# A change to a kernel

A Trainium2 kernel in Tile. Each change is traced through the code before it is run; then its result is given, and at the end why.

## The inputs

From the reference program:

~~~python
D_MODEL = 1024
BATCH = 1
SEQ = 256
DEPTH = 2
N_HEADS = 8
HEAD_DIM = 64
ATTN_WIDTH = N_HEADS * HEAD_DIM
CONV_WIDTH = 512
CONV_K = 31
DILATED_GROUPS = ((128, 1), (512, 4), (2048, 16))
BLK = 128
ROPE_THETA = 10000.0
N_EXPERT_GROUPS = 4
EXPERTS_PER_GROUP = 8
N_EXPERTS = N_EXPERT_GROUPS * EXPERTS_PER_GROUP
EXPERT_FF = 512
TOP_K_IN_GROUP = 2
MOE_BLOCK = 128
PLE_DIM = 256
EPS = 1e-6
NEG_INF = -1e30
W_IN_SPLITS = (ATTN_WIDTH, 2 * ATTN_WIDTH, 3 * ATTN_WIDTH,
               3 * ATTN_WIDTH + CONV_WIDTH, 3 * ATTN_WIDTH + 2 * CONV_WIDTH,
               3 * ATTN_WIDTH + 2 * CONV_WIDTH + D_MODEL)
W_IN_COLS = 3 * ATTN_WIDTH + 2 * CONV_WIDTH + 2 * D_MODEL
DEPTH_2 = 1
D_RNN = 1344
LRU_BLOCKS = 4
LRU_BLOCK_W = D_RNN // LRU_BLOCKS
CONV_W = 4
LRU_C = 8.0
N_HEADS_2 = 16
N_KV_GROUPS = 4
HEADS_PER_GROUP = N_HEADS_2 // N_KV_GROUPS
CMP_BLOCK = 32
CMP_STRIDE = 16
SEL_BLOCK = 64
N_SELECT = 16
WINDOW = 512
PHI_HIDDEN = 256
Q_BLOCK = 32
SEL_FORCED = 1e4
def setup_inputs(seed=0):
    out = dict(first_inputs(seed))
    for name, value in second_inputs(seed + 1).items():
        if name != "x":
            out[name + "_2"] = value
    return out
def setup_inputs(seed=0):
    import zlib
    import numpy as np
    out = dict(_drawn_inputs(seed))
    spreads = {}
    factors = {'b_route_group': 2.852,
     'gate_a_b_2': 8.0,
     'gate_x_b_2': 4.384,
     'phi_k_pe_2': 8.0,
     'phi_v_pe_2': 3.797,
     'q_norm_2': 8.0,
     'kc_norm_2': 8.0,
     'ks_norm_2': 8.0,
     'kw_norm_2': 8.0}
    for name, (base, spread) in spreads.items():
        noise = np.random.default_rng([zlib.crc32(name.encode()), seed]).standard_normal(out[name].shape)
        drawn = base * np.exp(spread * noise) if base else spread * noise
        out[name] = __import__('jax').numpy.asarray(drawn.astype(out[name].dtype))
    for name, factor in factors.items():
        out[name] = (out[name] * factor).astype(out[name].dtype)
    return out
~~~

## The kernel

This version passes the check below. Parts that the changes do not touch are left out, as marked.

~~~python
import math
from contextlib import ExitStack
import numpy as np
import concourse.bass as bass
import concourse.tile as tile
from concourse import mybir
from concourse._compat import with_exitstack
F32 = mybir.dt.float32
F32R = mybir.dt.float32r
I32 = mybir.dt.int32
U32 = mybir.dt.uint32
AF = mybir.ActivationFunctionType
ALU = mybir.AluOpType
AX = mybir.AxisListType
PSUM = bass.MemoryType.PSUM
DRAM = bass.MemoryType.DRAM
P = 128
T = 256
D = 1024
KD = D // P
# ... lines 21 to 25 left out
NE = 32
EF = 512
CAP = 32
NQ = NE // 4
# ... lines 30 to 32 left out
D_RNN = 1344
NX = 11
NH2 = 16
NG = 4
NC_ = 15
BIG = 1e30
MR_BUFS = 15
WP, WQ = 4, 3
NACC = 4
RING0, RING1 = 15, 20
SPLIT, SPLIT1 = "DP", "PD"
KR = 2
NG1 = 2
NY = 1
# ... lines 47 to 53 stand in the diff
C_COLS = 1408 + 64
FLEN = 512
def _consts():
    c = np.zeros((P, C_COLS), np.float32)
    c[:, C_ID:C_ID + P] = np.eye(P)
    c[:, C_J:C_J + P] = np.eye(P)[::-1]
    inv = np.power(np.float32(10000.0), -np.arange(0, HD, 2, dtype=np.float32) / np.float32(HD)).astype(np.float32)
    ang = np.arange(T, dtype=np.float32)[None, :] * inv[:, None]
    c[:, C_COS:C_COS + T] = np.tile(np.cos(ang), (4, 1))
    c[:, C_SIN:C_SIN + T] = np.tile(np.sin(ang), (4, 1))
    def lnmult(q, k):
        d = q[:, None] - k[None, :]
        cnt = (d <= 128) * 1 + ((d % 4 == 0) & (d <= 512)) + ((d % 16 == 0) & (d <= 2048))
        cnt = np.where(d >= 0, cnt, 0)
        return np.where(cnt > 0, 8.0 * np.log(np.maximum(cnt, 1)), -8.0 * BIG)
    c[:, C_MASK:C_MASK + P] = lnmult(np.arange(P), np.arange(P))
    c[:, C_MASK + P:C_MASK + 3 * P] = lnmult(P + np.arange(P), np.arange(T))
    i = np.arange(P)
    c[:, C_TRI:C_TRI + P] = (i[:, None] < i[None, :])
    c[:, C_ONE:C_ONE + P] = 1.0
    c[:, C_IOTA:C_IOTA + 64] = np.arange(64)[None, :]
    return c
def _buckets():
    c = np.zeros((33, FLEN), np.float32)
    dist = 255 - np.arange(FLEN)
    dd = np.maximum(dist, 0)
    df = np.maximum(dd.astype(np.float32), np.float32(1.0))
    large = 16 + (np.log(df / np.float32(16)) / np.float32(math.log(8.0)) * np.float32(16)).astype(np.int32)
    large = np.minimum(large, 31)
    b = np.where(dd < 16, dd, large)
    b = np.where(dist < 0, 32, b)
    c[b, np.arange(FLEN)] = 1.0
    return c
VEC, RV, NV = {}, {}, {}
BIGW = ["x", "p", "w_in", "w_attn_out", "w_conv_out", "w_out", "w_route_group", "w_route_expert", "b_route_group",
        "b_route_expert", "w_exp_gate", "w_exp_up", "w_exp_down", "w_ple_proj", "w_ple_gate", "norm_final",
        "w_in_2", "gate_a_w_2", "gate_x_w_2", "phi_k_w1_2", "phi_k_w2_2", "phi_v_w1_2", "phi_v_w2_2", "rel_bias_2",
        "proj_a_2", "proj_b_2", "w_out_2", "w_mlp_in_2", "w_mlp_out_2"]
def host_arrays(inp):
    out = {k: inp[k] for k in BIGW}
    out["consts"] = _consts()
    out["buck"] = _buckets()
    def cols(reg, items, p):
        got, n = [], 0
        for key, v in items:
            m = np.ascontiguousarray(v).reshape(-1, p).T
            reg[key] = n
            n += m.shape[1]
            got.append(m)
        return np.ascontiguousarray(np.concatenate(got, 1))
    it = []
# ... lines 105 to 110 stand in the diff
    it.append((("norm_mlp_2", 0), inp["norm_mlp_2"][0]))
    out["vec"] = cols(VEC, it, P)
    out["rv"] = cols(RV, [(nm, inp[nm][0]) for nm in ("gate_a_b_2", "gate_x_b_2", "lru_lambda_2")], RW)
    it = [(nm, np.concatenate([inp[nm][0]] * 2)) for nm in ("q_norm_2", "ks_norm_2", "kw_norm_2", "kc_norm_2")]
    it += [(nm, inp[nm][0]) for nm in ("phi_k_pe_2", "phi_v_pe_2")]
    it += [(nm, np.pad(inp[nm][0].reshape(-1, D_RNN), ((0, 0), (0, NX * P - D_RNN)))) for nm in ("conv_w_2", "conv_b_2")]
    out["nv"] = cols(NV, it, P)
    return out
class Kern:
    def __init__(self, ctx, tc, a, out):
        self.tc, self.nc, self.a, self.out, self.ctx = tc, tc.nc, a, out, ctx
        self.uid = 0
        self.nlo = 0
        self.split_by = SPLIT
        ec = ctx.enter_context
        self.cp = ec(tc.tile_pool(name="cp", bufs=1))
        self.wp = ec(tc.tile_pool(name="wp", bufs=WP))
        self.wq = ec(tc.tile_pool(name="wq", bufs=WQ))
        self.sm = ec(tc.tile_pool(name="sm", bufs=2))
        self.acc = ec(tc.tile_pool(name="acc", bufs=NACC, space=PSUM))
        self.aux = ec(tc.tile_pool(name="aux", bufs=8 - NACC, space=PSUM))
        self.hp = ec(tc.tile_pool(name="hp", bufs=3))
        self.loads, self.gates = [], ()
        self.dr = ec(tc.tile_pool(name="dr", bufs=1, space=DRAM))
    def n(self, s="t"):
        self.uid += 1
        return f"{s}_{self.uid}"
    def ps(self, pool=None):
        return (pool or self.acc).tile([P, 512], F32, tag="ps", name=self.n("ps"))
    def h8(self, dt=F32):
        return self.hp.tile([P, 2 * D], dt, tag="h8", name=self.n("h8"))
    def new_hT(self, get=None):
        self.hT = [(get or self.h8)(F32R).rearrange("p (k t) -> p k t", k=KD) for _ in range(2)]
    def new_hn(self):
        self.hn = self.h8().rearrange("p (t d) -> p t d", t=2)
    def slot(self, dt=F32):
        return self.mr.tile([P, 2 * D], dt, tag="mw", name=self.n("mw"))
    def held(self, dt=F32):
        t = self.slot(dt)
        self.nc.gpsimd.memset(t[:, 0:1].bitcast(F32), 0.0)
        return t
    def mm(self, out, lhsT, rhs, start, stop):
        return self.nc.tensor.matmul(out, lhsT, rhs, start=start, stop=stop)
# ... lines 154 to 158 left out
    def split(self, hi, lo, src):
        self.nc.scalar.copy(hi, src)
        self.nc.vector.tensor_tensor(lo, src, hi.bitcast(F32), op=ALU.subtract)
    def wload(self, src, kp, nk, ncol, perm=None, p0=0):
        nc = self.nc
        raw = self.wp.tile([P, 1024], F32, tag="raw", name=self.n("raw"))
        ps = slice(p0, p0 + kp)
        v = raw[ps, :nk * ncol].rearrange("p (k n) -> p k n", k=nk)
        if isinstance(src, list):
            h = kp // len(src)
            for i, sr in enumerate(src):
                nc.sync.dma_start(v[i * h:(i + 1) * h], sr)
        elif isinstance(src, tuple):
            w = ncol // len(src)
            for i, sr in enumerate(src):
                nc.sync.dma_start(v[:, :, i * w:(i + 1) * w], sr)
        else:
# ... lines 176 to 182 stand in the diff
            hv, lv = hi[ps, :nk * ncol], lo[ps, :nk * ncol]
            nc.scalar.copy(hv, raw[ps, :nk * ncol])
            self.sub(lv, raw[ps, :nk * ncol], hv)
        else:
            f = lambda t: t[:, :nk * ncol].rearrange("p (k s h j) -> p k s h j", k=nk, s=2, h=4)
            g = v.rearrange("p k (h s j) -> p k s h j", h=4, s=2)
            for s in range(2):
                nc.scalar.copy(f(hi)[:, :, s], g[:, :, s])
                self.sub(f(lo)[:, :, s], g[:, :, s], f(hi)[:, :, s])
        r = "p (k n) -> p k n"
        return (hi[ps, :nk * ncol].rearrange(r, k=nk), lo[ps, :nk * ncol].rearrange(r, k=nk))
    def wsrc(self, w, c0, ncol, kp, r0, nk):
        return w[r0:r0 + kp * nk, c0:c0 + ncol].rearrange("(k p) n -> p k n", p=kp)
    def ws(self, w, c0, ncol, M, act, sink, kp=P, nkp=4, perm=None, nk=None, src=None, tail=0):
        nk = nk or w.shape[0] // kp
        nc_ = ncol // M
        ps = self.ps()
        pv = ps[:M, :nc_ * T].rearrange("p (c t) -> p c t", c=nc_)
        parts = [(k0, min(nkp, nk - k0)) for k0 in range(0, nk, nkp)] + [(nk, 1)] * (tail > 0)
        for k0, n_k in parts:
            if k0 == nk:
                wv = self.wload(self.wsrc(w, c0, ncol, tail, nk * kp, 1), tail, 1, ncol, p0=P - tail)
            elif src is None:
                wv = self.wload(self.wsrc(w, c0, ncol, kp, k0 * kp, n_k), kp, n_k, ncol, perm)
            else:
                wv = self.wload(src(k0, n_k), kp, n_k, ncol, perm)
            last = k0 == parts[-1][0]
            for c in range(nc_):
                for n, (i, j) in enumerate(((0, 0), (0, 1), (1, 0))):
                    for k in range(n_k):
                        kk = k0 + k
                        self.mm(pv[:, c], wv[i][:, k, c * M:(c + 1) * M], act(j, kk), c == 0 and kk == 0 and n == 0,
                                last and c == nc_ - 1 and k == n_k - 1 and n == 2)
        sink(c0 // ncol, pv)
    def as_(self, w, c0, ncol, act, sink, nkp=2):
        nk = w.shape[0] // P
        pss = [self.ps() for _ in range(2)]
        for k0 in range(0, nk, nkp):
            wv = self.wload(self.wsrc(w, c0, ncol, P, k0 * P, nkp), P, nkp, ncol)
            for tt in range(2):
                for k in range(nkp):
                    kk = k0 + k
                    for n, (j, i) in enumerate(((0, 0), (0, 1), (1, 0))):
                        self.mm(pss[tt][:, :ncol], act(j, kk)[:, tt * P:(tt + 1) * P], wv[i][:, k, :],
                                kk == 0 and n == 0, kk == nk - 1 and n == 2)
        for tt in range(2):
# ... lines 229 to 234 left out
    def sq_part(self, i, src, c0, cw, tag="ss", vector=False):
# ... lines 236 to 238 left out
        for tt in range(2):
            junk = self.sm.tile([P, 512], F32, tag="junk", bufs=1, name=self.n("junk"))
            xs, acc = src[:, tt, c0:c0 + cw], self.ss[:, i, tt:tt + 1]
            if vector:
                nc.vector.tensor_tensor_reduce(out=junk[:, :cw], in0=xs, in1=xs, scale=1.0, scalar=0.0, op0=ALU.mult, op1=ALU.add, accum_out=acc)
            else:
                nc.scalar.activation(junk[:, :cw], xs, AF.Square, accum_out=acc)
    def ssq(self, n):
# ... lines 247 to 250 left out
        self.rstd(r, self.ss[:, 0], 1.0 / D, 2)
        return r
    def row(self, r):
        nc = self.nc
        dg = self.sm.tile([P, 512], F32, tag="junk", bufs=1, name=self.n("dg"))
        ps = self.ps(self.aux)
        for tt in range(2):
            nc.vector.tensor_scalar_mul(dg[:, tt * P:(tt + 1) * P], self.ident, r[:, tt:tt + 1])
            self.mm(ps[:, tt * P:(tt + 1) * P], self.ones, dg[:, tt * P:(tt + 1) * P], True, True)
        return ps
    def row_sb(self, r):
        rb = self.sm.tile([P, T], F32, tag="rB", bufs=1, name=self.n("rB"))
        self.nc.scalar.copy(rb, self.row(r)[:, :T])
# ... lines 264 to 271 stand in the diff
            ps = self.ps(self.aux)
            if plus is not None:
                parts = [(j, tt) for j in range(2) for tt in range(2)]
                for n in range(2):
                    for j, tt in parts:
                        w = plus[:, tt, j * P:(j + 1) * P] if n else src[:, tt, kds[j] * P:(kds[j] + 1) * P]
                        self.mm(ps[:, j * T + tt * P:j * T + (tt + 1) * P], w, self.ident, n == 0 and j + tt == 0, n == 1 and j + tt == 2)
            for j, kd in enumerate(kds if plus is None else ()):
                for tt in range(2):
                    self.turned = nc.tensor.transpose(ps[:, j * T + tt * P:j * T + (tt + 1) * P], src[:, tt, kd * P:(kd + 1) * P], self.ident)
            for j, kd in enumerate(kds):
                pj, g = ps[:, j * T:(j + 1) * T], self.vec[:, gcol + kd:gcol + kd + 1]
                if dst is not None:
                    if j == 0:
                        nc.vector.tensor_scalar_mul(dst[:, kd, :], pj, g)
                    else:
                        nc.scalar.activation(dst[:, kd, :], pj, AF.Copy, scale=g)
                else:
                    nc.scalar.activation(self.hT[0][:, kd, :], pj, AF.Copy, scale=g)
                    nc.vector.scalar_tensor_tensor(self.hT[1][:, kd, :], pj, g, self.hT[0][:, kd, :].bitcast(F32),
                                                   op0=ALU.mult, op1=ALU.subtract)
    def setup(self):
        nc, a, cp = self.nc, self.a, self.cp
        self.x = cp.tile([P, 2, D], F32, name="x")
        xs = a["x"][0].rearrange("(t p) d -> p t d", p=P)
        for i in range(4):
            nc.sync.dma_start(self.x[:, :, i * 256:(i + 1) * 256], xs[:, :, i * 256:(i + 1) * 256])
# ... lines 299 to 303 left out
        self.ident = cst[:, C_ID:C_ID + P]
# ... lines 305 to 320 left out
        g = VEC["norm_mix_2", 0]
        gf = VEC["norm_final", 0]
        nc.vector.tensor_tensor(self.vec[:, g:g + KD], self.vec[:, g:g + KD], self.vec[:, gf:gf + KD], op=ALU.mult)
        for l in range(DEPTH):
            w0 = VEC["w_dw", l]
            nc.vector.tensor_scalar_mul(self.vec[:, w0:w0 + 4 * CK], self.vec[:, w0:w0 + 4 * CK], 0.5)
            g0 = VEC["ln_conv_g", l]
            nc.vector.tensor_scalar_mul(self.vec[:, g0:g0 + 8], self.vec[:, g0:g0 + 8], 0.5)
    def layer(self, l):
# ... lines 330 to 334 left out
        if l == 0:
            self.new_hT()
            self.turn(self.x, VEC["norm_mix", l])
# ... lines 338 to 342 left out
        self.loads, self.ahead, self.gates = [], [], AHEAD
        with tc.tile_pool(name=f"d1_{l}", bufs=1) as dp:
            self.split_by = SPLIT1
            s8 = self.slot
# ... lines 347 to 356 left out
            w0, bd = VEC["w_dw", l], VEC["b_dw", l]
            def sink_cg(c, ps):
# ... lines 359 to 361 left out
                nc.scalar.activation(th, th, AF.Tanh, scale=0.5)
# ... lines 363 to 366 left out
            for i in range(2):
                self.ws(w_in, 2048 + 256 * i, 256, P, act, sink_cg)
                if l == 0 and i == 1:
                    with tc.issue_after(self.loads[5].ins):
# ... lines 371 to 373 left out
                self.ws(w_in, 1536 + 256 * i, 256, P, act, sink_cu)
# ... lines 375 to 381 left out
            def norm_silu():
                pm = self.ps(self.aux)
                for c in range(4):
                    self.mm(pm[:, :T], self.ones512, cacc[:, c, :], c == 0, c == 3)
# ... lines 386 to 388 left out
                pcol = self.ps(self.aux)
                for tt in range(2):
                    for c in range(4):
                        self.mm(pcol[:, tt:tt + 1], thc[:, c, tt * P:(tt + 1) * P], self.ones[:, 0:1], c == 0, c == 3)
# ... lines 393 to 395 left out
                g0 = VEC["ln_conv_g", l]
                b0 = VEC["ln_conv_b", l]
# ... lines 398 to 413 left out
            for grp in range(2):
                for nm, base in (("q", 0), ("k", 512)):
                    def sink_r(c, ps, key=(nm, grp)):
# ... lines 417 to 424 left out
                    self.ws(w_in, base + 256 * grp, 256, P, act, sink_r, perm=True)
            self.as_(w_in, 1024, 512, act, lambda tt, ps: nc.scalar.activation(v[:, tt, :], ps, AF.Copy, scale=r[:, tt:tt + 1]))
# ... lines 427 to 433 left out
            nm_ = dp.tile([P, NH, 2], F32, name="nm")
            den = dp.tile([P, NH, 2], F32, name="den")
            rows = ((0, 0, P), (1, P, T))
            for hp in range(NH // 2):
                if hp == 3:
                    cv = norm_silu()
                hs = (2 * hp, 2 * hp + 1)
                g = hp // 2
                q1, q2 = qk["q", g]
                k1, k2 = qk["k", g]
                pss = [self.ps(self.aux) for _ in hs]
                for tt, o, n in rows:
                    for i, (qq, kk) in enumerate(((q1, k1), (q2, k2))):
                        for j, h in enumerate(hs):
                            r = 32 * (h % 4)
                            self.mm(pss[j][:, o:o + n], qq[r:r + 32, tt * P:(tt + 1) * P], kk[r:r + 32, :n], i == 0, i == 1)
                ss = []
                for j, h in enumerate(hs):
                    s = part((2 * hp + j) % 4)
                    for tt, o, n in rows:
                        nc.vector.tensor_tensor_reduce(out=s[:, o:o + n], in0=pss[j][:, o:o + n], in1=self.mask[:, o:o + n], scale=-0.125,
                                                       scalar=3e38, op0=ALU.add, op1=ALU.min, accum_out=nm_[:, h, tt:tt + 1])
                    for tt, o, n in rows:
                        nc.scalar.activation(s[:, o:o + n], s[:, o:o + n], AF.Exp, bias=nm_[:, h, tt:tt + 1], scale=-1.0,
                                             accum_out=den[:, h, tt:tt + 1])
                    ss.append(s)
# ... lines 460 to 462 left out
                for j, h in enumerate(hs):
                    s = ss[j]
                    for tt, o, n in rows:
                        nc.scalar.activation(s[:, o:o + n], s[:, o:o + n], AF.Copy, scale=den[:, h, tt:tt + 1])
                    pt = self.ps(self.aux)
                    for b in range(3):
                        nc.tensor.transpose(pt[:, b * P:(b + 1) * P], s[:, b * P:(b + 1) * P], self.ident)
                    pT = dB[:, 1024 + 512 * j:1024 + 512 * j + 3 * P]
                    nc.scalar.copy(pT, pt[:, :3 * P])
                    pTs.append(pT)
                po = self.ps(self.aux)
                for j, h in enumerate(hs):
                    self.mm(po[64 * j:64 * j + 64, 0:T], v[:, 0, h * HD:(h + 1) * HD], pTs[j][:, 0:T], True, False)
                for j, h in enumerate(hs):
                    self.mm(po[64 * j:64 * j + 64, P:T], v[:, 1, h * HD:(h + 1) * HD], pTs[j][:, T:T + P], False, True)
                self.split(oT[0][:, hp, :], oT[1][:, hp, :], po[:, :T])
            def sink_g(c, ps):
                c -= 10
                dst = tha if c < 4 else thb
                d = dst[:, 2 * (c % 4):2 * (c % 4) + 2, :]
                nc.vector.tensor_tensor(d, ps, rB2, op=ALU.mult)
                nc.scalar.activation(d, d, AF.Tanh, scale=0.5)
            for i in range(8):
                self.ws(w_in, 2560 + 256 * i, 256, P, act, sink_g)
# ... lines 487 to 491 left out
            bo = VEC["b_conv_out", l]
# ... lines 493 to 500 left out
            for i in range(4):
                self.ws(a["w_attn_out"][l], 256 * i, 256, P, lambda j, k: oT[j][:, k, :], sink_a)
            for i in range(4):
                self.ws(a["w_conv_out"][l], 256 * i, 256, P, lambda j, k: cv[j][:, k, :], sink_b)
            for i in range(4):
                cs = slice(i * 256, (i + 1) * 256)
                def sink_o(tt, ps, cs=cs):
                    xs = self.x[:, tt, cs]
                    nc.vector.scalar_tensor_tensor(xs, ps, 0.5, xs, op0=ALU.mult, op1=ALU.add)
                self.as_(a["w_out"][l], i * 256, 256, lambda j, k: mg[j][:, k, :], sink_o, 4)
                if i == 0:
                    self.xT = self.h8().rearrange("p (k t) -> p k t", k=KD)
                self.turn(self.x, VEC["norm_ffn", l], dst=self.xT, kps=(i,))
                self.sq_part(i, self.x, i * 256, 256)
    def route(self, l, mp):
        nc, a = self.nc, self.a
        wr = mp.tile([P, KD, 36], F32, name="wr")
# ... lines 518 to 520 left out
        bg, be = a["b_route_group"], a["b_route_expert"]
# ... lines 522 to 531 left out
        gE, e2 = E2[:, :, :, 0], E2[:, :, :, 1]
        posm = mp.tile([P, 2, NE], F32, name="posm")
# ... lines 534 to 538 left out
        pls = [self.ps(self.aux) for _ in range(2)]
        def logits(ks):
            for k in ks:
                for tt in range(2):
                    self.mm(pls[tt][:, :36], self.xT[:, k, tt * P:(tt + 1) * P], wr[:, k, :], k == 0, k == KD - 1)
        logits(range(KR))
        with self.tc.issue_after(self.turned.ins):
            logits(range(KR, KD))
        for tt in range(2):
# ... lines 548 to 550 left out
        self.xq = self.h8()
        for tt in range(2):
# ... lines 553 to 558 left out
        for tt in range(2):
# ... lines 560 to 563 left out
        nc.vector.tensor_tensor(A, gE, e2, op=ALU.add)
        ps = self.ps(self.aux)
        self.mm(ps[:, 0:2 * NE], self.tri, A.rearrange("p t e -> p (t e)"), True, False)
        self.mm(ps[:, NE:2 * NE], self.ones, A[:, 0, :], False, True)
        nc.vector.scalar_tensor_tensor(posm.rearrange("p t e -> p (t e)"), ps[:, 0:64], 1.0, A.rearrange("p t e -> p (t e)"),
                                       op0=ALU.add, op1=ALU.mult)
        pc = self.ps(self.aux)
        for tt in range(2):
            self.mm(pc[:, :NE], self.ones, A[:, tt, :], tt == 0, tt == 1)
        def gates():
# ... lines 574 to 582 left out
            nc.vector.tensor_tensor(gE, gE, sc[:, :, 5:6].to_broadcast([P, 2, NE]), op=ALU.mult)
            nc.vector.tensor_tensor(e2, e2, sc[:, :, 6:7].to_broadcast([P, 2, NE]), op=ALU.mult)
            nc.vector.tensor_tensor(gE, gE, e2, op=ALU.add)
            cnt = mp.tile([P, NE], F32, name="cnt")
            nc.vector.tensor_copy(cnt, pc[:, :NE])
            nc.gpsimd.tensor_copy(posr, posm)
            rmax = mp.tile([P, 8], F32, name="rmax")
            cm = sc[:, 0, 7:8]
            nc.vector.max(out=rmax, in_=cnt)
            nc.vector.tensor_scalar(cnt[:, 0:7], iot[:, 1:8], float(CAP), rmax[:, 0:1], op0=ALU.mult, op1=ALU.is_lt)
            nc.vector.tensor_reduce(cm[:, 0:1], cnt[:, 0:7], axis=AX.X, op=ALU.add)
            ri = mp.tile([P, 1], I32, name="ri")
            nc.vector.tensor_copy(ri, cm[:, 0:1])
            return ri
# ... lines 597 to 636 stand in the diff
                                self.iota1.unsqueeze(1).unsqueeze(1).to_broadcast([P, 2, 4, CAP]), op=ALU.is_equal)
        sel2 = sel.rearrange("p t e c -> p t (e c)")
        self.selw = selw
        xg = self.xq[:, :1024].rearrange("p (k s) -> p k s", k=KD)
        G, U = self.ps(), self.ps()
        def gather(ks):
            ps = self.ps(self.aux)
            for j, k in enumerate(ks):
                for tt in range(2):
                    self.mm(ps[:, j * P:(j + 1) * P], self.hn[:, tt, k * P:(k + 1) * P], sel2[:, tt, :], tt == 0, tt == 1)
            k, n = ks[0], len(ks)
            nc.vector.tensor_tensor(xg[:, k:k + n, :], ps[:, :n * P].rearrange("p (k s) -> p k s", k=n),
# ... lines 649 to 668 stand in the diff
        if hook is not None:
            hook()
        nc.vector.tensor_tensor(sel, sel, gE[:, :, es].unsqueeze(3).to_broadcast([P, 2, 4, CAP]), op=ALU.mult)
# ... lines 672 to 720 stand in the diff
        with tc.tile_pool(name=f"m1_{l}", bufs=1) as mp:
            posm, posr, gE, gates = self.route(l, mp)
            pp = self.slot().rearrange("p (t d) -> p t d", t=2)
            pss = []
            wg = a["w_ple_gate"][l]
            end = l == DEPTH - 1
            wvs = {}
            def ple_k(kks, after=None):
                last = None
                for hf in range(2):
                    kp = kks[0] // 2
                    if (kp, hf) not in wvs:
                        wvs[kp, hf] = self.wload(self.wsrc(wg, hf * 512, 512, P, kp * 2 * P, 2), P, 2, 512)
                    wv = wvs[kp, hf]
                    with tc.issue_after(last.ins) if after and last else ExitStack():
                        for tt in range(2):
                            for kk in kks:
                                for n, (j, i) in enumerate(((0, 0), (0, 1), (1, 0))):
                                    last = self.mm(pss[hf][tt], self.hT[j][:, kk, tt * P:(tt + 1) * P], wv[i][:, kk % 2, :],
                                                   kk == 0 and n == 0, kk == KD - 1 and n == 2)
                    if after is not None:
                        after(hf, last)
            got = []
            def first():
                with tc.issue_after(self.selw.ins):
                    got.append(gates())
            def second():
                pin = self.slot()[:, :2 * PLE].rearrange("p (t d) -> p t d", t=2)
                nc.gpsimd.dma_start(pin, a["p"][l, 0].rearrange("(t p) d -> p t d", p=P))
                pts = self.slot(F32R)
                pT = [pts[:, 512 * i:512 * i + 512].rearrange("p (k t) -> p k t", k=2) for i in range(2)]
                ps = self.ps(self.aux)
                for k in range(2):
                    for tt in range(2):
                        nc.tensor.transpose(ps[:, k * T + tt * P:k * T + (tt + 1) * P], pin[:, tt, k * P:(k + 1) * P], self.ident)
                self.split(pts[:, 0:512], pts[:, 512:1024], ps)
                for hf in range(2):
                    self.as_(a["w_ple_proj"][l], hf * 512, 512, lambda j, k: pT[j][:, k, :],
                             lambda tt, ps, hf=hf: nc.scalar.activation(pp[:, tt, hf * 512:(hf + 1) * 512], ps, AF.Copy, scale=0.5))
                if l == 0:
                    self.block2_const()
            for q in range(NQ - NL):
                self.quad(l, q, posm, gE, hook=(first, second)[q] if q < 2 else None)
                if q == 3:
                    nx = nc.values_load(got[0][0:1, 0:1], min_val=0, max_val=7, skip_runtime_bounds_check_because="a sum of seven comparisons")
                    with tc.If(nx > 0), tc.For_i(0, nx, 1):
# ... lines 767 to 777 stand in the diff
                self.turn(self.x, VEC["norm_ple", l], kds=kds)
                c0 += cw
                if c0 % 256 == 0:
                    self.sq_part(c0 // 256 - 1, self.x, c0 - 256, 256)
                if c0 < D:
                    ple_k(kds)
            r = self.ssq(4)
            rh = self.sm.tile([P, 2], F32, tag="rh2", name=self.n("rh2"))
            nc.vector.tensor_scalar_mul(rh, r, 0.5)
            if end:
                self.gf = self.slot()[:, :D]
                ap = a["norm_final"]
                nc.sync.dma_start(self.gf, bass.AP(tensor=ap.tensor, offset=ap.offset, ap=[[0, P], [1, D]]))
                self.yf = self.slot().rearrange("p (t d) -> p t d", t=2)
            def after(hf, last):
                if hf == 0:
                    nxt.append(self.hT)
                    self.new_hT()
                    thr.append(self.slot())
                    nxt.append(self.hT)
                for c in range(2):
# ... lines 799 to 801 left out
                    for tt in range(2):
                        th = ths[:, tt]
                        nc.scalar.activation(th, pss[hf][tt][:, c * 256:(c + 1) * 256], AF.Tanh, scale=rh[:, tt:tt + 1])
                        nc.vector.scalar_tensor_tensor(th, th, 1.0, pp[:, tt, cs], op0=ALU.add, op1=ALU.mult)
                    self.hT = nxt[1]
                    with tc.issue_after(last.ins):
                        self.turn(self.x, VEC["norm_mix_2", 0] if end else VEC["norm_mix", l + 1], kds=(4 * hf + 2 * c, 4 * hf + 2 * c + 1), plus=ths)
# ... lines 809 to 812 left out
            for hf in range(2):
                for c in range(2):
                    n = 512 * (2 * hf + c)
                    xs = self.x[:, :, n // 2:n // 2 + 256]
                    nc.vector.tensor_tensor(xs, xs, thr[0][:, n:n + 512].rearrange("p (t d) -> p t d", t=2), op=ALU.add)
                    if end:
                        nc.vector.tensor_tensor(self.yf[:, :, n // 2:n // 2 + 256], xs, self.gf[:, n // 2:n // 2 + 256].unsqueeze(1).to_broadcast([P, 2, 256]), op=ALU.mult)
# ... lines 820 to 825 left out
    def final_norm(self, ssx, ssy):
# ... lines 827 to 833 left out
        self.rstd(r[:, 4:6], r[:, 2:4], 1.0 / D, 2)
# ... lines 835 to 839 left out
        nc.scalar.activation(self.x[:, 1, :], self.yf[:, 1, :], AF.Copy, scale=r1[:, 1:2])
    def block1(self):
        nc, tc = self.nc, self.tc
        with tc.tile_pool(name="mr", bufs=MR_BUFS) as mr:
            self.mr = mr
# ... lines 845 to 847 left out
    def block2_const(self):
# ... lines 849 to 859 left out
        nc.scalar.activation(z, z, AF.Exp, scale=-1.0)
# ... lines 861 to 872 left out
        tb = self.wp.tile([P, 1024], F32, tag="raw", name=self.n("raw"))
# ... lines 874 to 878 left out
        ps = self.ps(self.aux)
        self.mm(ps[:NH2, :FLEN], rb, bk, True, True)
# ... lines 881 to 883 left out
    def block2(self):
# ... lines 885 to 897 left out
        cw, cb = NV["conv_w_2"], NV["conv_b_2"]
        ba, bx = (RV[k] for k in ("gate_a_b_2", "gate_x_b_2"))
        with tc.tile_pool(name="rn", bufs=1) as rp, tc.tile_pool(name="rn2", bufs=2) as r2:
# ... lines 901 to 910 left out
            sx, sh = (self.dr.tile([D_RNN, T], F32, name=nm) for nm in ("sx", "sh"))
            half = D_RNN - (NX - 1) * P
            def conv(c, n, ps):
                nc.vector.tensor_tensor(ur[:n, c, 3:], ps, rB[:n], op=ALU.mult)
                nc.vector.tensor_scalar(xc[:n, c, :], ur[:n, c, 0:T], nv[:n, cw + c:cw + c + 1], nv[:n, cb + c:cb + c + 1], op0=ALU.mult, op1=ALU.add)
                for j in range(1, 4):
                    nc.vector.scalar_tensor_tensor(xc[:n, c, :], ur[:n, c, j:j + T], nv[:n, cw + NX * j + c:cw + NX * j + c + 1], xc[:n, c, :],
# ... lines 918 to 929 left out
            for i in range(5):
                self.ws(w_in, 256 * i, 256, P, act, sink_u)
            t0 = (NX - 1) * P
            self.ws(w_in, 0, 2 * half, P, act, sink_t, nkp=8,
# ... lines 934 to 936 left out
            for i in range(NY):
                self.ws(w_in[:, D_RNN:], 256 * i, 256, P, act, sink_ug)
            nc.sync.dma_start(HK, bass.AP(tensor=self.scr.tensor, offset=self.scr.offset, ap=[[1, P], [FLEN, NH2], [1, T]]))
            for b in range(4):
# ... lines 941 to 946 left out
                for o in range(3):
# ... lines 948 to 950 left out
                    for w, ps in ((wa, pa), (wx, px)):
                        for k in range(3):
                            for n, (i, j) in enumerate(((0, 0), (0, 1), (1, 0))):
                                self.mm(ps, w[i][:, k, o * RW:(o + 1) * RW], xp[j][:, k, :], k == 0 and n == 0, k == 2 and n == 2)
                    th = r2.tile([RW, T], F32, tag="th", name=self.n("th"))
                    nc.scalar.activation(th, pa, AF.Tanh, bias=rv[:, ba + c:ba + c + 1], scale=0.5)
                    nc.vector.tensor_scalar(W2[:, c, :], th, 1.0, spc[:, 0, c:c + 1], op0=ALU.add, op1=ALU.mult)
                    nc.scalar.activation(IX[:, c, :], px, AF.Tanh, bias=rv[:, bx + c:bx + c + 1], scale=0.5)
# ... lines 959 to 961 left out
                nc.scalar.activation(Aa[:, bs, :], W2[:, bs, :], AF.Exp, scale=-1.0)
# ... lines 963 to 965 left out
            for i in range(NY, 5):
                self.ws(w_in[:, D_RNN:], 256 * i, 256, P, act, sink_ug)
            gate_out = [self.h8().rearrange("p (c t) -> p c t", c=8)]
            def sink_g(c, ps):
                dst = gate_out[c // 4]
                d = dst[:, 2 * (c % 4):2 * (c % 4) + 2, :]
                nc.vector.tensor_tensor(d, ps, rB2, op=ALU.mult)
                nc.scalar.activation(d, d, AF.Tanh, scale=0.5)
            wg = w_in[:, 5296:7344]
            for i in range(NG1):
                self.ws(wg, 256 * i, 256, P, act, sink_g)
            nc.scalar.activation(W2, W2, AF.Sqrt, scale=0.25)
# ... lines 978 to 992 left out
        with tc.tile_pool(name="ns1", bufs=1) as sp_, tc.tile_pool(name="ns2", bufs=2) as s2p, tc.tile_pool(name="ns3", bufs=4) as s3p:
# ... lines 994 to 1001 left out
            def hstd(src, nh, tt=None):
# ... lines 1003 to 1007 left out
                if tt is None:
# ... lines 1009 to 1021 left out
            for i in range(2):
                self.ws(wc, 256 * i, 256, P, act, sink_c)
# ... lines 1024 to 1033 left out
            for kv, nm in enumerate(phi):
                nc.gpsimd.dma_start(w2[:, kv], a[nm + "_w2_2"][0].rearrange("(k p) n -> p k n", p=P))
            def phi_step(jq):
                wv = []
                for nm in phi:
                    raw = self.wp.tile([P, 1024], F32, tag="raw", name=self.n("raw"))
                    wv.append(raw.rearrange("p (k n) -> p k n", k=4))
                    nc.sync.dma_start(wv[-1], a[nm + "_w1_2"][0, jq * 512:(jq + 1) * 512, :].rearrange("(k p) n -> p k n", p=P))
                for j4 in range(4):
                    j = 4 * jq + j4
                    zps = []
                    for kv, nm in enumerate(phi):
                        pe = NV[nm + "_pe_2"]
                        zp = s3p.tile([P, NG, NC_], F32, tag="zp", name=self.n("zp"))
                        nc.vector.tensor_scalar_add(zp, zc[:, kv, :, 2 * j:2 * j + 16 * (NC_ - 1) + 1:16], nv[:, pe + j:pe + j + 1])
                        zps.append(zp.rearrange("p g c -> p (g c)"))
                    for kv in range(2):
                        self.mm(php[64 * kv:64 * kv + nz, :256], zps[kv], wv[kv][:, j4, :], j == 0, j == 15)
            for i in range(2):
# ... lines 1053 to 1060 left out
                for c in range(4 * i, 4 * i + 4, 2):
                    ps = self.ps(self.aux)
# ... lines 1063 to 1066 left out
            for i in range(2):
                kn = s2p.tile([P, 2, 256], F32, tag="kn", name=self.n("kn"))
                def sink_k(tt, ps, i=i, kn=kn):
# ... lines 1070 to 1072 left out
                    nc.scalar.activation(vv[:, tt, i, :], ps[:, 256:512], AF.Copy, scale=rr[:, tt:tt + 1])
                self.as_(w_in, 4224 + 512 * i, 512, act, sink_k)
                phi_step(2 + i)
                ps = self.ps(self.aux)
                for gp in range(2):
                    for tt in range(2):
                        nc.tensor.transpose(ps[:, gp * T + tt * P:gp * T + (tt + 1) * P], kn[:, tt, gp * P:(gp + 1) * P], self.ident)
                nc.scalar.activation(kT[:, 0:2, i, :], ps.rearrange("p (g t) -> p g t", g=2), AF.Copy, scale=nv[:, 1 + i:2 + i])
            pht = self.ps(self.aux)
            for kv in range(2):
                o = 64 * kv
                nc.scalar.activation(hs_[o:o + nz, :], php[o:o + nz, :256], AF.Gelu_apprx_tanh)
                for m in range(2):
                    c0 = (2 * kv + m) * 64
                    nc.tensor.transpose(pht[:, c0:c0 + nz], hs_[o:o + nz, m * P:(m + 1) * P], self.ident[o:o + nz, o:o + nz])
                nc.vector.tensor_copy(hid[:, kv, :, :, 0:NC_],
                                      pht[:, kv * 128:kv * 128 + 128].rearrange("p (m x) -> p m x", m=2)[:, :, :nz].rearrange("p m (g c) -> p m g c", g=NG))
            pkv = self.ps(self.aux)
            for kv in range(2):
                for m in range(2):
                    self.mm(pkv[:, kv * HD:(kv + 1) * HD], hid[:, kv, m].rearrange("p g c -> p (g c)"), w2[:, kv, m, :], m == 0, m == 1)
# ... lines 1094 to 1098 left out
            ps = self.ps(self.aux)
            nc.tensor.transpose(ps[:, :P], kcn.rearrange("p s d -> p (s d)"), self.ident)
# ... lines 1101 to 1104 left out
            def sink_gn(c, ps):
                nc.vector.tensor_tensor(gt, ps[:, 0], rB[:48], op=ALU.mult)
                nc.scalar.activation(gt, gt, AF.Tanh, scale=0.5)
                nc.vector.tensor_scalar(gt, gt, 1.0, 0.5, op0=ALU.add, op1=ALU.mult)
            self.ws(w_in[:, 5248:5296], 0, 48, 48, act, sink_gn, nkp=8)
# ... lines 1110 to 1117 left out
            pc = sp_.tile([P, 2, 4, NG, 32], F32, name="pc")
# ... lines 1119 to 1156 left out
            nm = sp_.tile([P, NH2, 4], F32, name="nm2")
# ... lines 1158 to 1225 left out
            for hf in range(2):
                def sink_o(tt, ps, hf=hf):
                    xs = self.x[:, tt, hf * 512:(hf + 1) * 512]
# ... lines 1229 to 1234 left out
        with tc.tile_pool(name="ml", bufs=1) as ml, tc.tile_pool(name="ml2", bufs=2) as ml2:
# ... lines 1236 to 1283 left out
~~~

## The check

Each version is built for the chip and then run in the instruction-level simulator with its race detector on. The run must end, and the outputs must be finite and agree with the reference within bounds. A version can fail by a data race, a semaphore race, a deadlock, NaN or inf, wrong values, a read of memory that it has not written, or a refusal by the build. The simulator fills memory that was never written with NaN and refuses most reads of bytes that still belong to an earlier tile. Tile gives a tile its slot at its first write; tiles of one tag take their slots in the order in which the code first writes them, while other ready work may be reordered; a deadlock over slots is found when the kernel is built.

## Change 1, to the kernel above

~~~diff
--- before.py
+++ after.py
@@ -47,7 +47,6 @@
 RQ = lambda nc: nc.scalar
 NL = 3
 CHUNKS = (256, 256, 256, 128, 128)
-NPRE = 4
 AHEAD = (6, 8, 10, 12, 14, 16)
 TCARGS = dict(schedule_with_timeline_sim=True)
 C_ID, C_ONE, C_COS, C_SIN, C_MASK, C_TRI, C_J, C_IOTA = 0, 128, 256, 512, 768, 1152, 1280, 1408
@@ -105,6 +104,7 @@
     for l in range(inp["norm_mix"].shape[0]):
         for nm in ("norm_mix", "norm_ffn", "norm_ple", "b_conv_out", "ln_conv_g", "ln_conv_b", "b_dw"):
             it.append(((nm, l), inp[nm][l]))
+        it.append((("norm_ffn_rows", l), np.ascontiguousarray(inp["norm_ffn"][l].reshape(P, KD).T)))
         it.append((("w_dw", l), np.ascontiguousarray(inp["w_dw"][l].reshape(CK, 4, P).transpose(1, 0, 2))))
     it.append((("norm_final", 0), inp["norm_final"]))
     it.append((("norm_mix_2", 0), inp["norm_mix_2"][0]))
@@ -176,7 +176,7 @@
             self.loads.append(nc.sync.dma_start(v, src))
             if len(self.loads) in self.gates:
                 with self.tc.issue_after(self.loads[-1].ins):
-                    self.ahead.append([self.epiece(*self.first_piece(len(self.ahead)), self.mr, "mw")])
+                    self.ahead.append(self.first_piece(len(self.ahead)))
         hi = self.wq.tile([P, 1024], F32R, tag="whi", name=self.n("whi"))
         lo = self.wq.tile([P, 1024], F32R, tag="wlo", name=self.n("wlo"))
         if perm is None:
@@ -264,8 +264,9 @@
         return rb
     def scale_hn(self, r):
         nc = self.nc
-        nc.vector.tensor_scalar_mul(self.hn[:, 0, :], self.x[:, 0, :], r[:, 0:1])
-        nc.scalar.activation(self.hn[:, 1, :], self.x[:, 1, :], AF.Copy, scale=r[:, 1:2])
+        hn, x = (t.rearrange("q t (k p) -> q t p k", k=KD) if n else t.rearrange("q t (p k) -> q t p k", k=KD) for n, t in ((1, self.hn), (0, self.x)))
+        nc.vector.tensor_scalar_mul(hn[:, 0], x[:, 0], r[:, 0:1])
+        nc.scalar.activation(hn[:, 1], x[:, 1], AF.Copy, scale=r[:, 1:2])
     def turn(self, src, gcol, dst=None, kps=(0, 1, 2, 3), kds=None, plus=None):
         nc = self.nc
         for kds in [kds] if kds else [(2 * kp, 2 * kp + 1) for kp in kps]:
@@ -597,40 +598,11 @@
         return posm, posr, gE, gates
     def quad(self, l, q, posm, gE, extra=False, hook=None):
         hd = self.quad_in(l, q, posm, gE, extra, hook)
-        for c0 in (0, 512):
-            self.quad_out((hd,), c0, 512)
+        self.quad_down(hd, l, q, extra)
     def quad_in(self, l, q, posm, gE, extra=False, hook=None):
         nc, a, tc = self.nc, self.a, self.tc
-        gcol = VEC["norm_ffn", l]
+        gcol = VEC["norm_ffn_rows", l]
         es = slice(4 * q, 4 * q + 4)
-        CW = 256 if extra else 512
-        early = {}
-        def piece(nm, k, c0, cw):
-            if extra:
-                return [self.epiece(a[nm][l, es], k, c0, cw, self.wp, "raw", queue=nc.gpsimd)]
-            if (nm, k, c0) in early:
-                return early.pop((nm, k, c0))
-            i = self.npiece
-            self.npiece += 1
-            if RING0 <= i < RING1:
-                got = []
-                for h in range(2):
-                    n = 2 * (i - RING0) + h
-                    pool, tag = (self.wp, "raw") if n < WP else (self.wq, ("whi", "wlo")[(n - WP) % 2])
-                    c, w, t = self.epiece(a[nm][l, es], k, c0 + 256 * h, 256, pool, tag)
-                    got.append((256 * h, w, t))
-                return got
-            if i == RING1:
-                return [self.epiece(a[nm][l, es], k, c0, cw, self.hp, "h8")]
-            if i < len(self.ahead):
-                return self.ahead[i]
-            if cw < EF:
-                n = EF // cw
-                if k % n == 0:
-                    self.parts = self.slot()
-                o = k % n * 4 * cw
-                return [self.epiece(a[nm][l, es], k, c0, cw, None, None, self.parts[:, o:o + 4 * cw])]
-            return [self.epiece(a[nm][l, es], k, c0, cw, self.mr, "mw")]
         b = 256 * (q % 2)
         sel = self.xq[:, 1024 + b:1280 + b].rearrange("p (t e c) -> p t e c", t=2, e=4)
         selw = nc.vector.tensor_tensor(sel, posm[:, :, es].unsqueeze(3).to_broadcast([P, 2, 4, CAP]),
@@ -649,20 +621,15 @@
                                     self.vec[:, gcol + k:gcol + k + n].unsqueeze(2).to_broadcast([P, n, P]), op=ALU.mult)
         for k in range(2):
             gather((k,))
-        for k in range(KD):
+        gather((2, 3))
+        for h in range(2):
             for nm, dst in (("w_exp_gate", G), ("w_exp_up", U)):
-                for c0 in range(0, EF, CW):
-                    for s0, sw, w in piece(nm, k, c0, CW):
-                        s0 += c0
-                        for e in range(4):
-                            last = self.mm(dst[32 * e:32 * e + 32, s0:s0 + sw], xg[:, k, 32 * e:32 * e + 32], w[:, e, :],
-                                           k == 0 and s0 == 0, k == KD - 1 and s0 + sw == EF)
-            if k < 3:
-                with tc.issue_after(last.ins):
-                    gather((2 * k + 2, 2 * k + 3))
-        if not extra and q < NQ - NL:
-            for f in range(NPRE):
-                early["w_exp_down", f, 0] = piece("w_exp_down", f, 0, EF)
+                for k, e, w in self.rows(l, q, nm, h, extra):
+                    last = self.mm(dst[32 * e:32 * e + 32, :], xg[:, 4 * h + k, 32 * e:32 * e + 32], w, h == 0 and k == 0, h == 1 and k == 3)
+                if h == 0:
+                    with tc.issue_after(last.ins):
+                        gather((4, 5) if nm == "w_exp_gate" else (6, 7))
+        self.early = [self.piece(l, q, "w_exp_down", e, 0) for e in range(4)] if not extra and q < NQ - NL else None
         if not extra:
             self.wk = self.slot()
         wk = self.wk
@@ -672,49 +639,96 @@
         pg = self.ps(self.aux)
         for tt in range(2):
             nc.tensor.transpose(pg[:, tt * P:(tt + 1) * P], sel2[:, tt, :], self.ident)
-        sg = wk[:, 0:512]
+        sg, sp = wk[:, 1024:1536], wk[:, 0:512]
         nc.scalar.activation(sg, G, AF.Silu)
-        nc.vector.tensor_tensor(sg, sg, U, op=ALU.mult)
+        nc.vector.tensor_tensor(sp.rearrange("s (f p) -> s p f", f=4), sg.rearrange("s (p f) -> s p f", f=4), U.rearrange("s (p f) -> s p f", f=4), op=ALU.mult)
         ph = self.ps(self.aux)
         for f in range(4):
-            nc.tensor.transpose(ph[:, f * P:(f + 1) * P], sg[:, f * P:(f + 1) * P], self.ident)
+            nc.tensor.transpose(ph[:, f * P:(f + 1) * P], sp[:, f * P:(f + 1) * P], self.ident)
         nc.scalar.copy(wk[:, 512:1024], ph)
         gT = wk[:, 0:T]
         nc.vector.tensor_copy(gT, pg[:, :T])
-        return wk, gT, piece, CW
+        return wk, gT
+    def rows(self, l, q, nm, h, extra, ws=None, c=0):
+        nr = 2 if nm == "w_exp_down" else 4
+        if extra:
+            for e in range(4):
+                w = self.piece(l, q, nm, e, h, True)
+                for k in range(nr):
+                    yield k, e, w(k)
+        else:
+            if c == 0:
+                self.ws4 = ws or [self.piece(l, q, nm, e, h) for e in range(4)]
+            for k in range(nr):
+                for e in range(4):
+                    yield k, e, self.ws4[e](k)
+    def erows(self, l, q, nm, e, r0, n):
+        return self.a[nm][l, 4 * q + e].rearrange("(p r) f -> p r f", p=P)[:, r0:r0 + n, :]
+    def piece(self, l, q, nm, e, h, extra=False):
+        nr, cols = (2, D) if nm == "w_exp_down" else (4, EF)
+        if extra:
+            return self.halves(l, q, nm, e, h, nr, cols, [(self.wp, "raw")] * 2, self.nc.gpsimd)
+        i = self.npiece
+        self.npiece += 1
+        if i < len(self.ahead):
+            return self.ahead[i]
+        if RING0 <= i < RING1:
+            ns = [2 * (i - RING0) + j for j in range(2)]
+            return self.halves(l, q, nm, e, h, nr, cols, [(self.wp, "raw") if n < WP else (self.wq, ("whi", "wlo")[(n - WP) % 2]) for n in ns], self.nc.sync)
+        return self.whole(l, q, nm, e, h, nr, cols, *((self.hp, "h8") if i == RING1 else (self.mr, "mw")))
+    def whole(self, l, q, nm, e, h, nr, cols, pool, tag):
+        t = pool.tile([P, 2 * D], F32, tag=tag, name=self.n(tag)).rearrange("p (r f) -> p r f", r=nr)
+        self.nc.sync.dma_start(t, self.erows(l, q, nm, e, h * nr, nr))
+        return lambda k: t[:, k, :]
+    def halves(self, l, q, nm, e, h, nr, cols, pools, queue):
+        ts, n = [], nr // 2
+        for j, (pool, tag) in enumerate(pools):
+            t = pool.tile([P, 1024], F32, tag=tag, name=self.n(tag)).rearrange("p (r f) -> p r f", r=n)
+            queue.dma_start(t, self.erows(l, q, nm, e, h * nr + j * n, n))
+            ts.append(t)
+        return lambda k: ts[k // n][:, k % n, :]
     def first_piece(self, i):
-        w = self.a[("w_exp_gate", "w_exp_up")[i % 2] if i < 2 * KD else "w_exp_down"][self.l, 0:4]
-        return (w, i // 2, 0, EF) if i < 2 * KD else (w, i % 4, EF * ((i - 2 * KD) // 4), EF)
-    def epiece(self, w, k, c0, cw, pool, tag, t=None, queue=None):
-        n = 1024 if tag in ("raw", "whi", "wlo") else 2 * D
-        t = pool.tile([P, n], F32, tag=tag, name=self.n(tag)) if t is None else t
-        t = t[:, :4 * cw].rearrange("p (e f) -> p e f", e=4)
-        (queue or self.nc.sync).dma_start(t, w[:, k * P:(k + 1) * P, c0:c0 + cw].rearrange("e p f -> p e f"))
-        return 0, cw, t
-    def quad_out(self, hds, d0, dw, pool=None):
-        nc = self.nc
+        h, m, e = i // 8 % 2, i // 4 % 2, i % 4
+        return self.whole(self.l, 0, ("w_exp_gate", "w_exp_up")[m], e, h, 4, EF, self.mr, "mw")
+    def quad_down(self, hd, l, q, extra):
+        wk, gT = hd
+        hTt = wk[:, 512:1024].rearrange("p (f s) -> p f s", f=4)
+        Y = [self.ps() for _ in range(2)]
+        for h in range(2):
+            for c in range(2):
+                for k, e, w in self.rows(l, q, "w_exp_down", h, extra, self.early if h == 0 else None, c):
+                    self.mm(Y[c][32 * e:32 * e + 32, :], hTt[:, 2 * h + k, 32 * e:32 * e + 32], w[:, c * 512:(c + 1) * 512],
+                            h == 0 and k == 0, h == 1 and k == 1)
+        for c in range(2):
+            y = wk[:, 1024 + 512 * c:1536 + 512 * c]
+            self.nc.scalar.copy(y, Y[c])
+            self.scatter([(gT, y)], c * 512, 512)
+    def scatter(self, parts, d0, dw):
+        for tt in range(2):
+            pc = self.ps(self.aux)
+            for i, (gT, y) in enumerate(parts):
+                self.mm(pc[:, :dw], gT[:, tt * P:(tt + 1) * P], y, i == 0, i == len(parts) - 1)
+            xs = self.x[:, tt, d0:d0 + dw]
+            self.nc.vector.tensor_tensor(xs, xs, pc[:, :dw], op=ALU.add)
+    def quads_out(self, hds, l, d0, dw, pool=None):
         self.ny += 1
         y0 = 1024 + 512 * (self.ny % 2)
-        ys = []
-        for i, (wk, gT, piece, CW) in enumerate(hds):
+        parts = []
+        n = EF // dw
+        for q, (wk, gT) in hds:
             hTt = wk[:, 512:1024].rearrange("p (f s) -> p f s", f=4)
             Y = self.ps(pool)
-            cw = min(CW, dw)
             for f in range(4):
-                for c0 in range(0, dw, cw):
-                    for s0, sw, w in piece("w_exp_down", f, d0 + c0, cw):
-                        s0 += c0
-                        for e in range(4):
-                            self.mm(Y[32 * e:32 * e + 32, s0:s0 + sw], hTt[:, f, 32 * e:32 * e + 32], w[:, e, :],
-                                    f == 0 and s0 == 0, f == 3 and s0 + sw == dw)
-            ys.append(wk[:, y0:y0 + dw])
-            nc.scalar.copy(ys[i], Y[:, :dw])
-        for tt in range(2):
-            pc = self.ps(self.aux)
-            for i, hd in enumerate(hds):
-                self.mm(pc[:, :dw], hd[1][:, tt * P:(tt + 1) * P], ys[i], i == 0, i == len(hds) - 1)
-            xs = self.x[:, tt, d0:d0 + dw]
-            nc.vector.tensor_tensor(xs, xs, pc[:, :dw], op=ALU.add)
+                if f % n == 0:
+                    slot = self.slot()
+                w = slot[:, f % n * 4 * dw:(f % n + 1) * 4 * dw].rearrange("p (e c) -> p e c", e=4)
+                self.nc.sync.dma_start(w, self.a["w_exp_down"][l, 4 * q:4 * q + 4].rearrange("e (p f) d -> p f e d", f=4)[:, f, :, d0:d0 + dw])
+                for e in range(4):
+                    self.mm(Y[32 * e:32 * e + 32, :dw], hTt[:, f, 32 * e:32 * e + 32], w[:, e, :], f == 0, f == 3)
+            y = wk[:, y0:y0 + dw]
+            self.nc.scalar.copy(y, Y[:, :dw])
+            parts.append((gT, y))
+        self.scatter(parts, d0, dw)
     def moe_ple(self, l):
         nc, tc, a = self.nc, self.tc, self.a
         self.npiece, self.gates, self.ny = 0, (), 0
@@ -767,11 +781,11 @@
                         nc.vector.tensor_scalar_add(posr, posr, -float(CAP))
                         for q_ in range(NQ):
                             self.quad(l, q_, posr, gE, extra=True)
-            hds = [self.quad_in(l, q, posm, gE) for q in range(NQ - NL, NQ)]
+            hds = [(q, self.quad_in(l, q, posm, gE)) for q in range(NQ - NL, NQ)]
             c0 = 0
             for i, cw in enumerate(CHUNKS):
                 kds = range(c0 // P, (c0 + cw) // P)
-                self.quad_out(hds, c0, cw, self.aux)
+                self.quads_out(hds, l, c0, cw, self.aux)
                 if i == 0:
                     self.new_hT(self.slot)
                     pss.extend([self.ps() for i in range(2)] for j in range(2))
~~~

### Trace

1. Hunks.
- `NPRE` is removed.
- `vec` gains `norm_ffn_rows`, 8 columns per layer.
- `wload`: `self.ahead` holds what the new `first_piece` returns (tag "mw").
- `scale_hn` writes `hn` through a permuted view.
- `quad` calls `quad_down`; `quad_in` loses `piece` and uses the new `gcol`.
- The G/U loop becomes `h`, `nm`, `rows`; the gathers move; `self.early` is added.
- Silu goes to `wk[:, 1024:1536]`, the product goes permuted to `wk[:, 0:512]`.
- New `rows`, `erows`, `piece`, `whole`, `halves`, `quad_down`, `scatter`, `quads_out` use tags "mw", "raw", "whi", "wlo", "h8" and pools `acc`, `aux`.
- `moe_ple` passes `(q, hd)` pairs.

2. Does the feature permutation agree with the weights? `scale_hn` writes `hn[k*128+p] = x[p*8+k]*r`, so gather block k has feature `8p+k` on partition p. `erows` with `"(p r) f -> p r f"` on 1024 rows gives r = 8, row `8p+r`, and `h*4+k` matches `xg[:, 4*h+k]`. For the gain, `reshape(P, KD).T` has `[k,p] = g[8p+k]`, and `cols` flattens it and takes `reshape(-1, p).T`, giving `vec[p,k] = g[8p+k]`. All three agree. Other readers of `hn` may stand in left-out lines 550 to 563.

3. Hidden permutation. `sp[f*128+p] = sg[4p+f]*U[4p+f]`, so transpose block f has hidden unit `4p+f` on partition p. `erows` on 512 rows gives r = 4, matched by `hTt[:, 2*h+k]`. `quads_out` uses `"e (p f) d -> p f e d", f=4`, the same map. The multiply has one PSUM input, `U`, and its output range is disjoint from `sg`. Silu writes `sg` before the read; later `y` copies reuse 1024:2048 of the same tile, tracked as write after read. `gT` overwrites `sp[0:256]` after the transposes read it.

4. Are gathers in place before use? Blocks 0, 1, 2, 3 are gathered before h = 0; (4, 5) follows the gate half and (6, 7) the up half, both before h = 1 reads blocks 4 to 7.

5. PSUM flags. G is started at `h == 0 and k == 0` once per expert, on partitions `32*e`. The Trainium skill, "PSUM — Partial Sum Buffer", states that a first matmul clears bits only in its bank and the quadrants it writes, so the four experts are independent in either loop order. `Y[0]` and `Y[1]` are separate tiles, each started at `h == 0 and k == 0`. In the `acc` pool, G, U, Y[0], Y[1] make 4 = NACC, and G and U are released by Silu and the multiply, which need no Y.

6. Prefetched pieces. `AHEAD` has 6 gates, so i = 0..5. `first_piece(0..3)` is gate e = 0..3, h = 0; i = 4, 5 is up e = 0, 1, h = 0. `piece` is called in the order gate h0 (0 to 3), up h0 (4 to 7), so the indices match.

7. Piece numbering in quad 0: gate h1 is 8 to 11, up h1 is 12 to 15, early down h0 is 16 to 19, down h1 is 20 to 23. Ring pieces 15 to 19 give n = 0..9: n = 0 to 3 are "raw" (WP = 4), n = 4 to 9 are three "whi" and three "wlo" (WQ = 3). All ten fit together. Piece 20 goes to "h8". `halves` shapes: gate n = 2, 2×512 = 1024; down n = 1, 1024 columns.

8. "mw" pressure in ordinary quads, MR_BUFS = 15. Four tiles of a group must be live together, because k is the outer loop. At the end of `quad_in`, four early tiles and `wk` are needed, and the gate/up tiles are released by matmuls that precede them. In `quad_down`, h = 1 needs four more, while the h = 0 tiles are released by earlier matmuls. In quad 1, `second` adds `pin`, `pts` and `pp`: at most 4 + 1 + 3 + 4 = 12. With `c == 1`, `rows` reuses `self.ws4` set at c = 0 of the same h, which is right. For `q >= NQ - NL`, `self.early` is None and unused.

9. `quads_out`. For dw = 256, n = 2: the slot changes at f = 0 and 2, with offsets 0 and 1024 of width 1024. For dw = 128, n = 4: offsets 0, 512, 1024, 1536. All lie within 2048. Three Y tiles come from `aux` (4 bufs), each copied out before `scatter`. Live "mw" tiles: three `wk`, `pp`, two `hT`, plus weight slots, well under 15. `y0` alternates 1536 and 1024, as before.

10. The extra path, inside `tc.If` and `For_i`. `rows` with `extra` takes two "raw" tiles per expert and consumes them before the next expert. In `quad_down` it ignores `c` and loads again for each c, which doubles traffic but gives the same values. Are "raw" slots free on entry? At q = 3 the ring tiles of quad 0 are consumed. Two tiles of four are needed at once, and their readers wait on no later "raw" tile. `self.early` becomes None there and quad 4 sets it afresh. `wk = self.wk` is quad 3's tile, as before; every range is rewritten before it is read.

11. Operand legality. Matmul operands are F32 on 128 partitions; the gate, up and `quad_down` expert matmuls have moving width 512 and output 32×512, one bank. Ring tiles are allocated F32 under "whi"/"wlo" with the same byte size. DMA sources have contiguous last dims: 2048 floats per partition in `whole`, dw floats in `quads_out`. In `scale_hn` dim 0 stays the partition, the output steps are 1 and 128 elements, and output and input are distinct tiles. SBUF growth is 16 columns, 64 bytes per partition.

12. "h8" pressure, 3 bufs. Piece 20 is now down e = 0, h = 1 of quad 0; before, index 20 fell at the first down piece after the four early ones, the same point. It now must be live with three "mw" tiles through both c passes. `hn` and `xq` hold two slots; the third was `xT`, last read by `logits` as far as printed, so it is free by then.

13. No step reached a fault. The riskiest new access is the permuted `hn` read by `gather`, closed by `erows` and the `reshape(P, KD).T` gain column, followed by the four-tile groups, closed by the counts in steps 7 and 8. Left-out readers of `hn` and the SBUF total cannot be checked. The forecast is a pass.

Verdict before the run: it passes the check (chance of passing: 80 in 100).

### Result

The version passed the check. It also gave the right result on a Trainium2 chip.

## Why change 1 passed

A near version deadlocked:

~~~text
DeadlockException: Deadlock detected!
Tile raw_454_3271 (needed by I-3272, InstDMACopy from kernel.py::676) is waiting for a slot of tag 'raw' of pool 'wp' (bufs=4); all of that tag's slots are held by raw_450_3263, raw_451_3265, raw_452_3267, raw_453_3269.
If the tiles on a line above must be live at the same time, raise bufs= for their tag or give some of them another tag.
  line 1285, in kernel: with tile.TileContext(nc, **TCARGS) as tc:
~~~

From that version to this one:

~~~diff
--- before.py
+++ after.py
@@ -625,8 +625,6 @@
         for h in range(2):
             for nm, dst in (("w_exp_gate", G), ("w_exp_up", U)):
-                ws = [self.piece(l, q, nm, e, h, extra) for e in range(4)]
-                for k in range(4):
-                    for e in range(4):
-                        last = self.mm(dst[32 * e:32 * e + 32, :], xg[:, 4 * h + k, 32 * e:32 * e + 32], ws[e](k), h == 0 and k == 0, h == 1 and k == 3)
+                for k, e, w in self.rows(l, q, nm, h, extra):
+                    last = self.mm(dst[32 * e:32 * e + 32, :], xg[:, 4 * h + k, 32 * e:32 * e + 32], w, h == 0 and k == 0, h == 1 and k == 3)
                 if h == 0:
                     with tc.issue_after(last.ins):
@@ -652,4 +650,17 @@
         nc.vector.tensor_copy(gT, pg[:, :T])
         return wk, gT
+    def rows(self, l, q, nm, h, extra, ws=None, c=0):
+        nr = 2 if nm == "w_exp_down" else 4
+        if extra:
+            for e in range(4):
+                w = self.piece(l, q, nm, e, h, True)
+                for k in range(nr):
+                    yield k, e, w(k)
+        else:
+            if c == 0:
+                self.ws4 = ws or [self.piece(l, q, nm, e, h) for e in range(4)]
+            for k in range(nr):
+                for e in range(4):
+                    yield k, e, self.ws4[e](k)
     def erows(self, l, q, nm, e, r0, n):
         return self.a[nm][l, 4 * q + e].rearrange("(p r) f -> p r f", p=P)[:, r0:r0 + n, :]
@@ -685,10 +696,8 @@
         Y = [self.ps() for _ in range(2)]
         for h in range(2):
-            ws = self.early if h == 0 and self.early else [self.piece(l, q, "w_exp_down", e, h, extra) for e in range(4)]
-            for k in range(2):
-                for c in range(2):
-                    for e in range(4):
-                        self.mm(Y[c][32 * e:32 * e + 32, :], hTt[:, 2 * h + k, 32 * e:32 * e + 32], ws[e](k)[:, c * 512:(c + 1) * 512],
-                                h == 0 and k == 0, h == 1 and k == 1)
+            for c in range(2):
+                for k, e, w in self.rows(l, q, "w_exp_down", h, extra, self.early if h == 0 else None, c):
+                    self.mm(Y[c][32 * e:32 * e + 32, :], hTt[:, 2 * h + k, 32 * e:32 * e + 32], w[:, c * 512:(c + 1) * 512],
+                            h == 0 and k == 0, h == 1 and k == 1)
         for c in range(2):
             y = wk[:, 1024 + 512 * c:1536 + 512 * c]
~~~

The deciding place is the `extra` path, where `piece` calls `halves` with `[(self.wp, "raw")] * 2`: two "raw" tiles per expert, against `WP` = 4 slots. The `if extra:` branch of `rows` puts `for e in range(4)` outside `k`, so one expert's two tiles are loaded and read before the next expert's are needed.

The near version built `ws = [self.piece(...) for e in range(4)]` with `k` outermost. That asks for 4 × 2 = 8 "raw" tiles. The `k == 0` matmul of expert 2 needs the fifth tile; the second tile of expert 0 is released only at `k == 3` and the first at `k == 1`, both behind it on TensorE. The message fits: `raw_454_3271` waits while `raw_450_3263`, `raw_451_3265`, `raw_452_3267` and `raw_453_3269` hold all four slots, likely the halves of experts 0 and 1. `quad_down` had the same eight-tile pattern (not reached).

The rule comes from the message: tiles of one tag that must be live together cannot exceed `bufs`. The k-outer order stays in the non-extra branch, protected because ring pieces 15 to 19 spread ten tiles over four "raw", three "whi" and three "wlo", and the other pieces go to "mw" with 15 slots, piece 20 to "h8". The chip run confirms the layout permutations for these inputs; whether it entered the `extra` loop is not shown.

The trace in hindsight. The forecast was right. Step 10 decided it: two "raw" tiles per expert, consumed before the next expert, against four slots. Step 7's count of ten ring tiles into 4 + 3 + 3 slots closes the k-outer case for the ring pieces, and step 8's count of at most 12 against 15 closes it for "mw". Step 12 is right on "index 20 fell at the first down piece after the four early ones": with `NPRE` = 4 the early pieces were 16 to 19 and popped without a new index, so 20 was the first piece at `c0` = 512, which is that point. Steps 2, 12 and 13 rested on left-out lines for readers of `hn` and `xT` and for the SBUF total; the build and the matching outputs settle those doubts.

To carry over. When a change reorders matmul loops over streamed weight tiles, count for each path, rarely run overflow paths included, how many tiles of one tag the outer loop keeps live at once, and compare with that pool's `bufs`.
